# A change to a kernel

A Trainium2 kernel in Tile for eight cores. Each change is traced through the code before it is run; then its result is given, and at the end why.

## The reference

~~~python
import math
import jax, jax.numpy as jnp
from jax import lax
import numpy as np
D_MODEL = 1024
BATCH = 1
SEQ = 256
DEPTH = 1
D_MIX = D_MODEL
ATTN_WIDTH = D_MIX // 2
CONV_WIDTH = D_MIX - ATTN_WIDTH
N_HEADS = 8
HEAD_DIM = ATTN_WIDTH // N_HEADS
CONV_KERNEL = 31
MOBA_BLOCK = 256
MOBA_TOPK = 3
Q_CHUNK = 64
ROPE_THETA = 10000.0
D_FF = -(-8 * D_MODEL // (3 * 256)) * 256
EPS = 1e-6
D_IN = 3 * ATTN_WIDTH + 2 * CONV_WIDTH
kernel_name = "hymba_conformer_moba_swiglu"
def rms_norm(x, g):
    xf = x.astype(jnp.float32)
    y = xf * lax.rsqrt(jnp.mean(xf * xf, axis=-1, keepdims=True) + EPS)
    return (y * g.astype(jnp.float32)).astype(x.dtype)
def layer_norm(x, g, b):
    xf = x.astype(jnp.float32)
    mu = jnp.mean(xf, axis=-1, keepdims=True)
    var = jnp.mean(jnp.square(xf - mu), axis=-1, keepdims=True)
    y = (xf - mu) * lax.rsqrt(var + EPS)
    return (y * g.astype(jnp.float32) + b.astype(jnp.float32)).astype(x.dtype)
def rope_tables(seq_len):
    pos = jnp.arange(seq_len, dtype=jnp.float32)
    inv_freq = ROPE_THETA ** (-jnp.arange(0, HEAD_DIM, 2, dtype=jnp.float32) / HEAD_DIM)
    ang = pos[:, None] * inv_freq[None, :]
    ang = jnp.concatenate([ang, ang], axis=-1)
    return jnp.cos(ang)[:, None, :], jnp.sin(ang)[:, None, :]
def apply_rope(x, cos, sin):
    xf = x.astype(jnp.float32)
    x1, x2 = jnp.split(xf, 2, axis=-1)
    rot = jnp.concatenate([-x2, x1], axis=-1)
    return (xf * cos + rot * sin).astype(x.dtype)
def moba_attention(q, k, v):
    B, H, S, Dh = q.shape
    n_blocks = -(-S // MOBA_BLOCK)
    pad = n_blocks * MOBA_BLOCK - S
    kp = jnp.pad(k, ((0, 0), (0, 0), (0, pad), (0, 0)))
    vp = jnp.pad(v, ((0, 0), (0, 0), (0, pad), (0, 0)))
    kb = kp.reshape(B, H, n_blocks, MOBA_BLOCK, Dh)
    vb = vp.reshape(B, H, n_blocks, MOBA_BLOCK, Dh)
    k_mean = jnp.mean(kb.astype(jnp.float32), axis=3)
    topk = min(MOBA_TOPK, n_blocks)
    scale = HEAD_DIM ** -0.5
    b_idx = jnp.arange(B)[:, None, None, None]
    h_idx = jnp.arange(H)[None, :, None, None]
    key_off = jnp.arange(MOBA_BLOCK)
    block_ids = jnp.arange(n_blocks)
    n_chunks = S // Q_CHUNK
    def chunk_fn(c):
        start = c * Q_CHUNK
        qc = lax.dynamic_slice_in_dim(q, start, Q_CHUNK, axis=2)
        q_pos = start + jnp.arange(Q_CHUNK)
        own = start // MOBA_BLOCK
        gate = jnp.einsum('bhqd,bhnd->bhqn', qc.astype(jnp.float32), k_mean)
        gate = jnp.where((block_ids < own)[None, None, None, :], gate, -jnp.inf)
        _, top_idx = lax.top_k(gate, topk)
        sel_valid = top_idx < own
        k_sel = kb[b_idx, h_idx, top_idx]
        v_sel = vb[b_idx, h_idx, top_idx]
        s_sel = jnp.einsum('bhqd,bhqnkd->bhqnk', qc, k_sel).astype(jnp.float32) * scale
        s_sel = jnp.where(sel_valid[..., None], s_sel, -jnp.inf)
        s_sel = s_sel.reshape(B, H, Q_CHUNK, topk * MOBA_BLOCK)
        k_own = lax.dynamic_slice_in_dim(kp, own * MOBA_BLOCK, MOBA_BLOCK, axis=2)
        v_own = lax.dynamic_slice_in_dim(vp, own * MOBA_BLOCK, MOBA_BLOCK, axis=2)
        s_own = jnp.einsum('bhqd,bhkd->bhqk', qc, k_own).astype(jnp.float32) * scale
        own_pos = own * MOBA_BLOCK + key_off
        s_own = jnp.where((own_pos[None, :] <= q_pos[:, None])[None, None], s_own, -jnp.inf)
        p = jax.nn.softmax(jnp.concatenate([s_own, s_sel], axis=-1), axis=-1)
        p_own = p[..., :MOBA_BLOCK].astype(v.dtype)
        p_sel = p[..., MOBA_BLOCK:].reshape(B, H, Q_CHUNK, topk, MOBA_BLOCK).astype(v.dtype)
        out = (jnp.einsum('bhqk,bhkd->bhqd', p_own, v_own)
               + jnp.einsum('bhqnk,bhqnkd->bhqd', p_sel, v_sel))
        return out
    outs = lax.map(chunk_fn, jnp.arange(n_chunks))
    return outs.transpose(1, 2, 0, 3, 4).reshape(B, H, S, Dh)
def conformer_conv(u, glu_b, dw_w, dw_b, ln_g, ln_b):
    u = u + glu_b.astype(u.dtype)
    a, g = jnp.split(u, 2, axis=-1)
    h = a * jax.nn.sigmoid(g)
    h = jnp.pad(h, ((0, 0), (CONV_KERNEL - 1, 0), (0, 0)))
    h = lax.conv_general_dilated(
        h, dw_w[:, None, :].astype(h.dtype), window_strides=(1,), padding='VALID',
        dimension_numbers=('NWC', 'WIO', 'NWC'), feature_group_count=CONV_WIDTH)
    h = h + dw_b.astype(h.dtype)
    h = layer_norm(h, ln_g, ln_b)
    return jax.nn.silu(h)
def setup_float32(seed: int = 0) -> dict:
    key = jax.random.key(0)
    ks = jax.random.split(key, 16)
    f32 = jnp.float32
    L = DEPTH
    def nrm(k, shape, scale):
        return jax.random.normal(k, shape, f32) * scale
    return {
        "x": jax.random.normal(ks[0], (BATCH, SEQ, D_MODEL), f32),
        "norm1_g": 1.0 + nrm(ks[1], (L, D_MODEL), 0.02),
        "w_in": nrm(ks[2], (L, D_MODEL, D_IN), D_MODEL ** -0.5),
        "glu_b": nrm(ks[3], (L, 2 * CONV_WIDTH), 0.02),
        "q_norm_g": 1.0 + nrm(ks[4], (L, HEAD_DIM), 0.02),
        "k_norm_g": 1.0 + nrm(ks[5], (L, HEAD_DIM), 0.02),
        "dw_w": nrm(ks[6], (L, CONV_KERNEL, CONV_WIDTH), CONV_KERNEL ** -0.5),
        "dw_b": nrm(ks[7], (L, CONV_WIDTH), 0.02),
        "conv_ln_g": 1.0 + nrm(ks[8], (L, CONV_WIDTH), 0.02),
        "conv_ln_b": nrm(ks[9], (L, CONV_WIDTH), 0.02),
        "w_out": nrm(ks[10], (L, D_MIX, D_MODEL), D_MIX ** -0.5),
        "norm2_g": 1.0 + nrm(ks[11], (L, D_MODEL), 0.02),
        "w_gate": nrm(ks[12], (L, D_MODEL, D_FF), D_MODEL ** -0.5),
        "w_up": nrm(ks[13], (L, D_MODEL, D_FF), D_MODEL ** -0.5),
        "w_down": nrm(ks[14], (L, D_FF, D_MODEL), D_FF ** -0.5),
    }
def reference_float32(x, norm1_g, w_in, glu_b, q_norm_g, k_norm_g, dw_w, dw_b, conv_ln_g,
              conv_ln_b, w_out, norm2_g, w_gate, w_up, w_down):
    B, S, _ = x.shape
    cos, sin = rope_tables(S)
    for l in range(DEPTH):
        h = rms_norm(x, norm1_g[l])
        proj = h @ w_in[l]
        q, k, v, u = jnp.split(proj, [ATTN_WIDTH, 2 * ATTN_WIDTH, 3 * ATTN_WIDTH], axis=-1)
        q = q.reshape(B, S, N_HEADS, HEAD_DIM)
        k = k.reshape(B, S, N_HEADS, HEAD_DIM)
        v = v.reshape(B, S, N_HEADS, HEAD_DIM)
        q = apply_rope(rms_norm(q, q_norm_g[l]), cos, sin)
        k = apply_rope(rms_norm(k, k_norm_g[l]), cos, sin)
        attn = moba_attention(q.transpose(0, 2, 1, 3), k.transpose(0, 2, 1, 3),
                              v.transpose(0, 2, 1, 3))
        attn = attn.transpose(0, 2, 1, 3).reshape(B, S, ATTN_WIDTH)
        conv = conformer_conv(u, glu_b[l], dw_w[l], dw_b[l], conv_ln_g[l], conv_ln_b[l])
        x = x + jnp.concatenate([attn, conv], axis=-1) @ w_out[l]
        h = rms_norm(x, norm2_g[l])
        x = x + (jax.nn.silu(h @ w_gate[l]) * (h @ w_up[l])) @ w_down[l]
    return x
_drawn_inputs = setup_float32
def setup_float32(seed=0):
    import zlib
    import numpy as np
    out = dict(_drawn_inputs(seed))
    spreads = {}
    factors = {'norm1_g': 4.977,
     'glu_b': 6.43,
     'q_norm_g': 8.0,
     'k_norm_g': 8.0,
     'dw_b': 9.299,
     'conv_ln_g': 19.186,
     'conv_ln_b': 19.161,
     'norm2_g': 4.096}
    for name, (base, spread) in spreads.items():
        noise = np.random.default_rng([zlib.crc32(name.encode()), seed]).standard_normal(out[name].shape)
        drawn = base * np.exp(spread * noise) if base else spread * noise
        out[name] = __import__('jax').numpy.asarray(drawn.astype(out[name].dtype))
    for name, factor in factors.items():
        out[name] = (out[name] * factor).astype(out[name].dtype)
    return out
def setup_inputs():
    return {k: jnp.asarray(v).astype(jnp.bfloat16) for k, v in setup_float32(0).items()}
def reference(**inputs):
    out = reference_float32(**{k: v.astype(jnp.float32) for k, v in inputs.items()})
    return jax.tree.map(lambda v: v.astype(jnp.bfloat16), out)
~~~

## The kernel

This version passes the check below.

~~~python
import numpy as np
from concourse import mybir
import concourse.bass as bass
F32 = mybir.dt.float32
BF = mybir.dt.bfloat16
ALU = mybir.AluOpType
ACTF = mybir.ActivationFunctionType
AX = mybir.AxisListType
G = [list(range(8))]
ALLAX = ("core_a", "core_b", "hbm")
def input_shard_spec():
    return {
        "w_out": (None, None, ALLAX),
        "w_gate": (None, None, ALLAX),
        "w_up": (None, None, ALLAX),
        "w_down": (None, None, ALLAX),
        "dw_w": (None, None, ALLAX),
        "dw_b": (None, ALLAX),
        "conv_ln_g": (None, ALLAX),
        "conv_ln_b": (None, ALLAX),
        "norm2_g": (None, ALLAX),
    }
def _consts():
    pos = np.arange(256, dtype=np.float32)
    inv = (10000.0 ** (-np.arange(0, 64, 2, dtype=np.float32) / 64)).astype(np.float32)
    ang = pos[:, None] * inv[None, :]
    cos, sin = np.cos(ang), np.sin(ang)
    tab = np.stack([cos, -sin, sin], 1).reshape(2, 128, 3, 32).transpose(1, 0, 2, 3)
    return tab.reshape(128, 192)
def kernel(tc, ins, outs):
    nc = tc.nc
    cs_d = nc.inline_tensor(_consts(), name="c_cs")
    x = ins["x"][0]
    out = outs[0][0]
    w_in = ins["w_in"][0]
    sync = mybir.DependencyInfo(mybir.DependencyClass.Sync, mybir.DependencyReason.DATA)
    def after(later, earlier):
        tc.add_manual_dep(later.ins, earlier.ins.name, sync, reason="load placement")
    with tc.sbuf_pool(name="sb", bufs=1) as sb, tc.psum_pool(name="ps", bufs=1) as ps, \
            nc.allow_non_contiguous_dma(reason="column slices"):
        T = lambda shape, dt, name: sb.tile(shape, dt, name=name)
        def P(shape, dt, name, tag):
            return ps.tile(shape, dt, name=name, tag=tag, bufs=4 if tag == "mm" else 2)
        stg = [T([128, 9, 2], F32, f"stg{t}") for t in range(2)]
        SP = ((0, 64), (64, 64), (128, 128))
        mix = [T([128, 8, n], BF, f"mix{q}") for q, (_, n) in enumerate(SP)]
        h2 = [T([128, 8, 128], BF, f"h2_{t}") for t in range(2)]
        s2g = [T([128, 8, 1], F32, f"s2g{t}") for t in range(2)]
        ag = [[T([128, w, 128], BF, f"ag{t}{f}") for f, w in enumerate((8, 8, 6))] for t in range(2)]
        y = [T([128, 8, 128], BF, f"y{t}") for t in range(2)]
        shared = stg + s2g + mix + h2 + ag[0] + ag[1] + y
        xh = [T([128, 2, 512], BF, f"xh{c}") for c in range(2)]
        g1n = T([8, 128], BF, "g1n")
        win = [T([128, 8, 64], BF, f"win{b}") for b in range(5)]
        cs = T([128, 192], F32, "cs")
        gqk = T([128, 2, 64], BF, "gqk")
        dwn = T([31, 64], BF, "dwn")
        glun = T([2, 64], BF, "glun")
        dwbn = T([1, 64], BF, "dwbn")
        lnn = T([2, 64], BF, "lnn")
        g2n = T([1, 128], BF, "g2n")
        x_own = T([128, 2, 128], BF, "x_own")
        wout = T([128, 8, 128], BF, "wout")
        wg = T([128, 8, 352], BF, "wg")
        wu = T([128, 8, 352], BF, "wu")
        wd = T([128, 22, 128], BF, "wd")
        xr = x.rearrange("(t p) f -> p t f", p=128)
        wv = w_in.rearrange("(k p) (b f) -> p k b f", p=128, f=512)
        with tc.manual_schedule(), \
                tc.collective(replica_groups=G, shared_outs=[t[:] for t in shared], sems=15) as cc:
            *sem_st, sem_h0, sem_y0, sem_ya, sem_y1 = cc.sems
            sem_st, sem_q = sem_st[0:2], sem_st[2:]
            sem_m, sem_h, sem_s, sem_f = sem_q[0:3], sem_q[3:5], sem_q[5:3:-1], sem_q[6:9]
            def loads(items):
                done, todo, group = {}, [], []
                for k, (eng, tile, o, i) in enumerate(items):
                    if not isinstance(eng, tuple):
                        if group:
                            done[(s, 16 * len(group))] = group
                        s, group = tc.alloc_semaphore(f"ld_{tile.name}"), []
                    group.append(tile[:])
                    todo.append((eng[0] if isinstance(eng, tuple) else eng, o, i, s))
                done[(s, 16 * len(group))] = group
                with tc.tile_critical(done=done):
                    for eng, o, i, s in todo:
                        eng.dma_start(out=o, in_=i).then_inc(s, 16)
            def gather(dst, src, sem, pattern="R p f -> S p R f", **sizes):
                inc = cc.remote_dma_broadcast_einops(dst, src, remote_sem=sem, repeat=pattern, strict_dest=False,
                                                      sizes=sizes or None)
                cc.wait_inc(sem, inc, acquire=[dst])
            dum = T([128, 512], BF, "dum")
            nc.vector.memset(dum[:], 0.0)
            junk = T([1, 4], F32, "junk")
            nc.scalar.preload_act_table(ACTF.Exp)
            nc.scalar.dma_start(out=g1n[:], in_=ins["norm1_g"][0].rearrange("(k f) -> k f", f=128))
            for c in range(2):
                nc.sync.dma_start(out=xh[c][:], in_=xr[:, :, c * 512:(c + 1) * 512])
            nc.sync.dma_start(out=dwn[:], in_=ins["dw_w"][0])
            apid = nc.scalar.partition_id()
            for b in (4, 3):
                nc.scalar.dma_start(out=win[b][:], in_=wv[:, :, b, bass.ds(apid * 64, 64)])
            spid = nc.sync.partition_id()
            glu2 = ins["glu_b"][0].rearrange("(u f) -> u f", u=2)[:, bass.ds(spid * 64, 64)]
            wl = [(nc.sync, win[b], win[b][:], wv[:, :, b, bass.ds(spid * 64, 64)]) for b in range(3)]
            nc.sync.dma_start(out=glun[:], in_=glu2)
            nc.sync.dma_start(out=win[1][:], in_=wv[:, :, 1, bass.ds(spid * 64, 64)])
            loads(wl[0:1] + [((nc.sync,), dwbn, dwbn[:], ins["dw_b"][:, :])] + wl[2:3])
            nc.sync.dma_start(out=g2n[:], in_=ins["norm2_g"][:, :])
            for i, n in enumerate(("conv_ln_g", "conv_ln_b")):
                nc.sync.dma_start(out=lnn[i:i + 1, :], in_=ins[n][:, :])
            onesf = T([128, 128], F32, "ones")
            nc.gpsimd.memset(onesf[:], 1.0)
            ident = T([128, 128], BF, "ident")
            nc.gpsimd.affine_select(out=ident[:], in_=onesf[:], pattern=[[-1, 128]], compare_op=ALU.is_equal,
                                    fill=0.0, base=0, channel_multiplier=1)
            nc.gpsimd.dma_start(out=cs[:], in_=cs_d[:, :])
            for i, n in enumerate(("q_norm_g", "k_norm_g")):
                nc.gpsimd.dma_start(out=gqk[:, i, :], in_=ins[n][0].partition_broadcast(128))
            mask = T([128, 256], BF, "mask")
            nc.vector.memset(mask[:], 0.0)
            nc.gpsimd.affine_select(out=mask[:, 128:256], in_=mask[:, 0:128], pattern=[[-1, 128]],
                                    compare_op=ALU.is_ge, fill=-1e30, base=0, channel_multiplier=1)
            hsh = T([128, 288], BF, "hsh")
            nc.vector.memset(hsh[:, 0:30], 0.0)
            nc.vector.memset(hsh[:, 285:288], 0.0)
            for t in range(2):
                nc.vector.memset(stg[t][:, 8, 0:1], 0.0)
                nc.vector.memset(stg[t][:, 8, 1:2], 1e-6 / (2 ** 18 if t else 1))
            mhalf = T([128, 4], F32, "mhalf")
            nc.vector.memset(mhalf[:], -0.5)
            onecb = T([128, 1], BF, "onecb")
            nc.vector.memset(onecb[:], 1.0)
            onesr = T([1, 128], BF, "onesr")
            nc.vector.memset(onesr[:], 1.0)
            identf = T([128, 128], F32, "identf")
            nc.vector.tensor_copy(identf[:], ident[:])
            ident2 = T([128, 64], BF, "ident2")
            for h in range(2):
                hs = slice(64 * h, 64 * h + 64)
                nc.vector.tensor_copy(ident2[hs, :], ident[hs, hs])
            eps8 = T([128, 8], F32, "eps8")
            nc.vector.memset(eps8[:], 1e-6 / 8)
            warm = [0]
            def dummies(n, wp=None, tag="sm"):
                if wp is None:
                    warm[0] += 1
                    wp = P([128, 512], F32, f"warm{warm[0]}", tag)[:]
                for _ in range(n):
                    nc.tensor.matmul(wp, lhsT=dum[:, 0:128], rhs=dum[:, 0:wp.shape[-1]], start=True, stop=True)
            nc.sync.dma_start(out=x_own[:], in_=xr[:, :, bass.ds(spid * 128, 128)])
            wov = ins["w_out"][0].rearrange("(s r p) f -> s p r f", s=2, p=64)
            for s in range(2):
                nc.sync.dma_start(out=wout[64 * s:64 * s + 64], in_=wov[s])
            wgv = ins["w_gate"][0].rearrange("(k p) f -> p k f", p=128)
            wuv = ins["w_up"][0].rearrange("(k p) f -> p k f", p=128)
            nc.sync.dma_start(out=wg[:, 0:2], in_=wgv[:, 0:2])
            w0 = P([128, 512], F32, "w0", "mm")[:]
            dummies(5, w0)
            ssx = T([128, 2, 2], F32, "ssx")
            sqj = T([128, 2, 512], BF, "sqj")
            sqk = T([128, 2, 512], BF, "sqk")
            def squares(c):
                nc.scalar.activation(out=sqj[:, c], in_=xh[c][:, 0, :], func=ACTF.Square, scale=1.0 / 32,
                                     accum_out=ssx[:, 0, c:c + 1])
                nc.vector.scalar_tensor_tensor(out=sqk[:, c], in0=xh[c][:, 1, :], scalar=1.0 / 1024, in1=xh[c][:, 1, :],
                                               op0=ALU.mult, op1=ALU.mult, accum_out=ssx[:, 1, c:c + 1])
            g1p = P([128, 8], BF, "g1p", "sm")
            nc.tensor.transpose(g1p[:], g1n[:], ident[0:8, 0:8])
            sc1 = T([128, 8], F32, "sc1")
            xgT = T([128, 8, 256], BF, "xgT")
            xts = {}
            def xT(k):
                xts[k] = P([128, 2, 128], BF, f"xt{k}", {2: "sm", 3: "mm", 4: "mm", 5: "mm", 7: "sm"}.get(k, "xt"))[:]
                for t in range(2):
                    nc.tensor.transpose(xts[k][:, t, :], xh[k // 4][:, t, (k % 4) * 128:(k % 4) * 128 + 128], ident[:])
            def xev(k, eng):
                src = xts[k].rearrange("p t f -> p (t f)")
                if eng == "v":
                    nc.vector.tensor_scalar(out=xgT[:, k, :], in0=src, scalar1=sc1[:, k:k + 1], scalar2=None,
                                            op0=ALU.mult)
                else:
                    nc.scalar.activation(out=xgT[:, k, :], in_=src, func=ACTF.Copy, scale=sc1[:, k:k + 1])
            v1t = P([128, 16], F32, "v1t", "sm")
            v1p = v1t[:]
            squares(0)
            nc.vector.tensor_copy(sc1[:], g1p[:])
            xT(0)
            dummies(1, w0)
            for h in range(2):
                hs = slice(64 * h, 64 * h + 64)
                nc.tensor.matmul(v1t[hs, :], lhsT=dwn[:], rhs=ident[0:31, h:h + 31:2], start=True, stop=True)
            xT(1)
            xT(2)
            squares(1)
            xev(0, "v")
            sc2 = T([128, 16], F32, "sc2")
            nc.vector.tensor_scalar(out=sc2[:], in0=v1p, scalar1=0.5, scalar2=None, op0=ALU.mult)
            msx = T([128, 2], F32, "msx")
            nc.vector.scalar_tensor_tensor(out=msx[:], in0=ssx[:, :, 0], scalar=1e-6, in1=ssx[:, :, 1], op0=ALU.add,
                                           op1=ALU.add)
            rsx = T([128, 2], F32, "rsx")
            nc.gpsimd.tensor_tensor(out=rsx[:], in0=msx[:], in1=mhalf[:, 0:2], op=ALU.pow)
            dg = T([128, 16, 64], BF, "dg")
            def taps(eng, j0, j1):
                sh = [128, j1 - j0, 64]
                eng.tensor_tensor(out=dg[:, j0:j1], in0=ident2[:].unsqueeze(1).to_broadcast(sh),
                                  in1=sc2[:, j0:j1].unsqueeze(2).to_broadcast(sh), op=ALU.mult)
            xT(3)
            xev(1, "v")
            xT(4)
            xT(5)
            xev(2, "s")
            xev(3, "s")
            taps(nc.gpsimd, 5, 16)
            xT(6)
            xT(7)
            xev(4, "v")
            xev(5, "s")
            xev(6, "v")
            xev(7, "s")
            taps(nc.vector, 0, 5)
            rbp = P([128, 128], F32, "rbp", "sm")
            rbc = T([128, 128], F32, "rbc")
            ga = {u: P([128, 128], F32, f"ga{u}", "mm")[:] for u in (4, 3)}
            def glu(u, k):
                for t in range(2):
                    nc.tensor.matmul(ga[u][64 * t:64 * t + 64, :], lhsT=win[u][:, k, :],
                                     rhs=xgT[:, k, t * 128:(t + 1) * 128], start=(k == 0), stop=(k == 7))
            for k in range(5):
                glu(4, k)
            for t in range(2):
                nc.tensor.matmul(rbp[64 * t:64 * t + 64, :], lhsT=rsx[:, t:t + 1].to_broadcast([128, 64]),
                                 rhs=identf[:], start=True, stop=True)
            glu(4, 5)
            glu(4, 6)
            glu(4, 7)
            v1q = P([128, 2], F32, "v1q", "sm")
            for h in range(2):
                nc.tensor.matmul(v1q[64 * h:64 * h + 64, :], lhsT=glun[:], rhs=ident[0:2, 0:2], start=True, stop=True)
            for k in range(8):
                glu(3, k)
            nc.vector.tensor_copy(rbc[:], rbp[:])
            hgg, glb = (T([128, 1], F32, n) for n in ("hgg", "glb"))
            nc.scalar.mul(hgg[:], v1q[:, 1:2], 0.5)
            nc.scalar.copy(glb[:], v1q[:, 0:1])
            gsv = T([128, 128], F32, "gsv")
            nc.vector.tensor_tensor(out=gsv[:], in0=ga[4], in1=rbc[:], op=ALU.mult)
            th = T([128, 128], F32, "th")
            nc.scalar.activation(out=th[:], in_=gsv[:], func=ACTF.Tanh, scale=0.5, bias=hgg[:])
            asv = T([128, 128], F32, "asv")
            nc.vector.tensor_tensor(out=asv[:], in0=ga[3], in1=rbc[:], op=ALU.mult)
            th1 = T([128, 128], F32, "th1")
            nc.vector.tensor_scalar(out=th1[:], in0=th[:], scalar1=1.0, scalar2=None, op0=ALU.add)
            for t, o in ((0, 30), (1, 157)):
                hs = slice(64 * t, 64 * t + 64)
                nc.vector.scalar_tensor_tensor(out=hsh[hs, o:o + 128], in0=asv[hs], scalar=glb[hs], in1=th1[hs],
                                               op0=ALU.add, op1=ALU.mult)
            nc.vector.tensor_copy(hsh[64:128, 29:157], hsh[0:64, 30:158])
            nc.vector.tensor_copy(hsh[0:64, 158:286], hsh[64:128, 157:285])
            At = T([128, 2, 4, 32], F32, "At")
            Bt = T([128, 2, 2, 2, 32], F32, "Bt")
            tabs = cs[:, 0:192].rearrange("p (t c d) -> p t c d", t=2, c=3)
            g4 = gqk.rearrange("p i (s d) -> p (i s) d", s=2)
            nc.gpsimd.tensor_tensor(out=At[:], in0=tabs[:, :, 0, :].unsqueeze(2).to_broadcast([128, 2, 4, 32]),
                                    in1=g4.unsqueeze(1).to_broadcast([128, 2, 4, 32]), op=ALU.mult)
            for s in range(2):
                nc.gpsimd.tensor_tensor(out=Bt[:, :, :, s, :],
                                        in0=tabs[:, :, 1 + s, :].unsqueeze(2).to_broadcast([128, 2, 2, 32]),
                                        in1=gqk[:, :, 32 - 32 * s:64 - 32 * s].unsqueeze(1).to_broadcast([128, 2, 2, 32]),
                                        op=ALU.mult)
            qk = {i: P([128, 2, 64], F32, f"qk{i}", "mm")[:] for i in (1, 0)}
            for i in (1, 0):
                for t in range(2):
                    for k in range(8):
                        nc.tensor.matmul(qk[i][:, t, :], lhsT=xgT[:, k, t * 128:(t + 1) * 128], rhs=win[i][:, k, :],
                                         start=(k == 0), stop=(k == 7))
            v_ps = {}
            def value(t):
                v_ps[t] = P([128, 64], F32, f"v_ps{t}", "mm")[:]
                for k in range(8):
                    nc.tensor.matmul(v_ps[t], lhsT=xgT[:, k, t * 128:(t + 1) * 128], rhs=win[2][:, k, :],
                                     start=(k == 0), stop=(k == 7))
            s_ps = [P([128, 256], F32, f"s{t}", "mm") for t in range(2)]
            for t in range(2):
                n = 128 * (t + 1)
                nc.tensor.matmul(s_ps[t][:, 0:n], lhsT=ident[:], rhs=mask[:, 256 - n:256], start=True, stop=False)
            cv = [P([128, 64], F32, f"cv{t}", "xt")[:] for t in range(2)]
            for t in range(2):
                nc.tensor.matmul(cv[t], lhsT=onesr[:], rhs=dwbn[:], start=True, stop=False)
            for t in range(2):
                for j in range(16):
                    op = nc.tensor.matmul(cv[t], lhsT=hsh[:, 2 * j + 128 * t:2 * j + 128 * t + 128], rhs=dg[:, j, :],
                                          start=False, stop=(j == 15))
                    if j == (13, 15)[t]:
                        cvi = op
                for w, src, k0, k1 in (((wg, wgv, 2, 4),), ((wg, wgv, 4, 8), (wu, wuv, 0, 7)))[t]:
                    ld = nc.sync.dma_start(out=w[:, k0:k1], in_=src[:, k0:k1])
                    after(ld, cvi)
            sqd = T([128, 64], F32, "sqd")
            ssq = T([128, 2, 2], F32, "ssq")
            m1 = T([128, 2, 2, 64], F32, "m1")
            m2 = T([128, 2, 2, 2, 32], F32, "m2")
            m2f = m2[:].rearrange("p t i s d -> p t i (s d)")
            y4 = T([128, 2, 2], F32, "y4")
            r4 = T([128, 2, 2], F32, "r4")
            rk = T([128, 2, 64], F32, "rk")
            qkb = T([128, 2, 2, 64], BF, "qkb")
            def qk_squares(i):
                for t in range(2):
                    nc.scalar.activation(out=sqd[:], in_=qk[i][:, t, :], func=ACTF.Square, accum_out=ssq[:, i, t:t + 1])
            def qk_norm(i):
                return nc.vector.scalar_tensor_tensor(out=y4[:, i, :], in0=msx[:], scalar=64e-6, in1=ssq[:, i, :],
                                                      op0=ALU.mult, op1=ALU.add)
            def qk_pow(i):
                nc.gpsimd.tensor_tensor(out=r4[:, i, :], in0=y4[:, i, :], in1=mhalf[:, 0:2], op=ALU.pow)
            def rope_cos(i):
                return nc.vector.tensor_tensor(out=m1[:, :, i, :], in0=qk[i],
                                               in1=At[:, :, 2 * i:2 * i + 2, :].rearrange("p t s d -> p t (s d)"),
                                               op=ALU.mult)
            def rope_sin(i):
                qkh = qk[i].rearrange("p t (s d) -> p t s d", s=2)
                for s_ in range(2):
                    op = nc.vector.tensor_tensor(out=m2[:, :, i, s_, :], in0=qkh[:, :, 1 - s_, :],
                                                 in1=Bt[:, :, i, s_, :], op=ALU.mult)
                return op
            qk_squares(1)
            qk_squares(0)
            qk_norm(1)
            qk_pow(1)
            rope_cos(1)
            rope_sin(1)
            rope_cos(0)
            nc.vector.tensor_tensor(out=rk[:], in0=m1[:, :, 1, :], in1=m2f[:, :, 1, :], op=ALU.add)
            rope_sin(0)
            s4 = T([128, 2, 2], F32, "s4")
            csq = T([128, 2, 64], F32, "csq")
            cvs = T([128, 2, 64], F32, "cvs")
            for t in range(2):
                nc.scalar.activation(out=cvs[:, t, :], in_=cv[t], func=ACTF.Copy, scale=1.0 / 512,
                                     accum_out=s4[:, t, 0:1])
                nc.scalar.activation(out=csq[:, t, :], in_=cv[t], func=ACTF.Square,
                                           scale=512.0 ** -0.5 / (512.0 if t else 1.0),
                                           accum_out=s4[:, t, 1:2])
                gather(stg[t][:, 0:8], s4[:, t, :], sem_st[t])
            for t in range(2):
                nc.vector.tensor_scalar(out=qkb[:, t, 1, :], in0=rk[:, t, :], scalar1=r4[:, 1, t:t + 1], scalar2=8.0,
                                        op0=ALU.mult, op1=ALU.mult)
                nc.vector.tensor_tensor(out=qkb[:, t, 0, :], in0=m1[:, t, 0, :], in1=m2f[:, t, 0, :], op=ALU.add)
                if t == 0:
                    qk_norm(0)
                    qk_pow(0)
            wdv = ins["w_down"][0].rearrange("(r c) f -> r c f", r=8)
            def down_load(f):
                j0, w = ((0, 8), (8, 8), (16, 6))[f]
                return nc.sync.dma_start(
                    out=wd[:, j0:j0 + w],
                    in_=wdv[:, 16 * j0:16 * (j0 + w)].rearrange("r (q j) f -> r q j f", j=w))
            v_sb = T([128, 2, 64], BF, "v_sb")
            qkT = [T([64, 2, 128], BF, f"qkT{t}") for t in range(2)]
            value(0)
            v2p = P([128, 4], F32, "v2p", "sm")
            nc.tensor.matmul(v2p[64:128, 0:2], lhsT=lnn[:], rhs=ident[0:2, 0:2], start=True, stop=True)
            nc.tensor.matmul(v2p[:, 3:4], lhsT=g2n[:], rhs=ident[0:1, 0:1], start=True, stop=True)
            hln = T([128, 2], F32, "hln")
            nc.scalar.mul(hln[64:128, :], v2p[64:128, 0:2], 0.5)
            g2 = T([128, 1], F32, "g2")
            nc.scalar.copy(g2[:], v2p[:, 3:4])
            for t in range(2):
                tq = P([64, 2, 128], BF, f"tq{t}", "sm")
                for i in range(2):
                    nc.tensor.transpose(tq[:, i, :], qkb[:, t, i, :], ident[:])
                nc.scalar.copy(qkT[t][:], tq[:])
            for t in range(2):
                for u in range(t + 1):
                    nc.tensor.matmul(s_ps[t][:, u * 128:u * 128 + 128], lhsT=qkT[t][:, 0, :], rhs=qkT[u][:, 1, :],
                                     start=False, stop=(u == t))
            value(1)
            nm = T([128, 2], F32, "nm")
            bs = T([128, 2], F32, "bs")
            smx = T([128, 2], F32, "smx")
            rc = T([128, 2], BF, "rc")
            pe = T([128, 3, 128], BF, "pe")
            pev = lambda tl, t: tl[:, t:2 * t + 1, :].rearrange("p b f -> p (b f)")
            def rowmax(t):
                nc.vector.tensor_reduce(out=nm[:, t:t + 1], in_=s_ps[t][:, 0:128 * (t + 1)], axis=AX.X, op=ALU.max,
                                        negate=True)
            def bias(t):
                nc.vector.tensor_tensor(out=bs[:, t:t + 1], in0=nm[:, t:t + 1], in1=r4[:, 0, t:t + 1], op=ALU.mult)
            def expo(t):
                nc.scalar.activation(out=pev(pe, t), in_=s_ps[t][:, 0:128 * (t + 1)], func=ACTF.Exp,
                                     scale=r4[:, 0, t:t + 1], bias=bs[:, t:t + 1], accum_out=smx[:, t:t + 1])
            mus = T([128, 2, 2], F32, "mus")
            ve = T([128, 2], F32, "ve")
            rl = T([128, 2], F32, "rl")
            m1s = T([128, 1], F32, "m1s")
            def moments(t):
                nc.vector.tensor_reduce(out=mus[:, t, :], in_=stg[t][:].rearrange("p r a -> p a r"), axis=AX.X, op=ALU.add)
            def variance(t, m):
                nc.vector.scalar_tensor_tensor(out=ve[:, t:t + 1], in0=m, scalar=m, in1=mus[:, t, 1:2],
                                               op0=ALU.mult, op1=ALU.subtract, reverse1=True)
                nc.gpsimd.tensor_tensor(out=rl[:, t:t + 1], in0=ve[:, t:t + 1], in1=mhalf[:, 0:1], op=ALU.pow)
            moments(0)
            nc.vector.tensor_scalar(out=v_sb[:, 0, :], in0=v_ps[0], scalar1=rsx[:, 0:1], scalar2=None, op0=ALU.mult)
            variance(0, mus[:, 0, 0:1])
            moments(1)
            rowmax(0)
            nc.scalar.mul(m1s[:], mus[:, 1, 0:1], 1.0 / 512)
            z = T([128, 2, 64], BF, "z")
            zA, zB = ([P([128, 128], F32, f"z{n}{t}", ("sm", "xt")[t]) for t in range(2)] for n in "AB")
            pt = T([128, 3, 128], BF, "pt")
            tz = T([128, 2, 128], F32, "tz")
            yh = T([128, 2, 128], F32, "yh")
            co = T([128, 2, 128], BF, "co")
            at_sb = T([64, 2, 128], BF, "at_sb")
            H = slice(64, 128)
            def zT(t):
                for zz in (zB, zA):
                    nc.tensor.matmul(zz[t][64:128, :], lhsT=z[:, t, :], rhs=ident[:], start=True, stop=True)
            def tanh(t):
                nc.scalar.activation(out=tz[H, t, :], in_=zA[t][H, :], func=ACTF.Tanh, scale=hln[H, 0:1],
                                     bias=hln[H, 1:2])
            def affine(t):
                nc.vector.tensor_scalar(out=yh[H, t, :], in0=zB[t][H, :], scalar1=hln[H, 0:1], scalar2=hln[H, 1:2],
                                        op0=ALU.mult, op1=ALU.add)
            def conv_out(t):
                return nc.vector.scalar_tensor_tensor(out=co[H, t, :], in0=tz[H, t, :], scalar=1.0, in1=yh[H, t, :],
                                                      op0=ALU.add, op1=ALU.mult)
            def probs(t):
                ptp = [P([128, 128], BF, f"ptp{t}{b}", "mm") for b in range(t + 1)]
                for b in range(t + 1):
                    nc.tensor.transpose(ptp[b][:], pe[:, t + b, :], ident[:])
                return ptp
            at = {}
            def attend(t):
                at[t] = P([64, 128], F32, f"attn{t}", "mm")[:]
                for b in range(t + 1):
                    nc.tensor.matmul(at[t], lhsT=v_sb[:, b, :], rhs=pt[:, t + b, :], start=(b == 0), stop=(b == t))
            rcb = T([64, 2, 128], F32, "rcb")
            def recip(t):
                with nc.allow_low_precision(reason="the divided values are rounded to bf16 as well"):
                    nc.vector.reciprocal(rc[:, t:t + 1], smx[:, t:t + 1])
            def spread(t, copy):
                rcp = P([64, 128], F32, f"rcp{t}", "mm")
                nc.tensor.matmul(rcp[:], lhsT=rc[:, t:t + 1].to_broadcast([128, 64]), rhs=ident[:], start=True, stop=True)
                return lambda: copy(rcb[:, t, :], rcp[:])
            def ratio(t):
                nc.vector.tensor_tensor(out=at_sb[:, t, :], in0=at[t], in1=rcb[:, t, :], op=ALU.mult)
            def norm(t):
                eng, src, mean = (nc.gpsimd, cvs[:, 1, :], m1s[:]) if t else (nc.vector, cv[0], mus[:, 0, 0:1])
                eng.tensor_scalar(out=z[:, t, :], in0=src, scalar1=mean, scalar2=rl[:, t:t + 1], op0=ALU.subtract,
                                  op1=ALU.mult)
            def part(q):
                p0, n = SP[q]
                return slice(p0 % 128, p0 % 128 + n), p0 // 128
            xo = [P([128, n], F32, f"xo{q}", "mm" if q == 2 else "sm")[:] for q, (_, n) in enumerate(SP)]
            def own(q):
                nc.tensor.matmul(xo[q], lhsT=x_own[:, part(q)[1], :], rhs=ident[:, part(q)[0]], start=True, stop=False)
            variance(1, m1s[:])
            bias(0)
            expo(0)
            norm(0)
            norm(1)
            rowmax(1)
            dummies(1, zB[0][:])
            dummies(1, zA[0][:])
            zT(0)
            ptp0 = probs(0)
            recip(0)
            bias(1)
            tanh(0)
            expo(1)
            spread0 = spread(0, nc.vector.tensor_copy)
            nc.scalar.activation(out=v_sb[:, 1, :], in_=v_ps[1], func=ACTF.Copy, scale=rsx[:, 1:2])
            affine(0)
            nc.vector.tensor_copy(pt[:, 0, :], ptp0[0][:])
            dummies(3, zA[1][:])
            attend(0)
            spread0()
            ld = nc.sync.dma_start(out=wu[:, 7:8], in_=wuv[:, 7:8])
            after(ld, conv_out(0))
            ratio(0)
            zT(1)
            ptp1 = probs(1)
            recip(1)
            own(0)
            own(1)
            tanh(1)
            spread1 = spread(1, nc.scalar.copy)
            nc.scalar.copy(pt[:, 1, :], ptp1[0][:])
            affine(1)
            nc.vector.tensor_copy(pt[:, 2, :], ptp1[1][:])
            spread1()
            conv_out(1)
            nc.vector.tensor_copy(junk[:, 2:3], rcb[0:1, 1, 0:1])
            attend(1)
            dummies(2, zA[1][:])
            ratio(1)
            def pos(tile, q):
                p0, n = SP[q]
                return tile[:, p0 // 128, p0 % 128:p0 % 128 + n]
            def mix_send(q, conv):
                src = pos(co[H] if conv else at_sb, q)
                inc = cc.remote_dma_broadcast_einops(mix[q][H if conv else slice(0, 64)], src, remote_sem=sem_m[q],
                                                     repeat="R p f -> S p R f", strict_dest=False)
                if not conv:
                    cc.wait_inc(sem_m[q], 2 * inc, acquire=[mix[q][:]])
            mix_send(0, True)
            mix_send(0, False)
            mix_send(1, True)
            mix_send(1, False)
            mix_send(2, True)
            mix_send(2, False)
            x2g = T([128, 2, 128], BF, "x2g")
            x2s = T([128, 2, 128], BF, "x2s")
            x2b = T([128, 2, 128], BF, "x2b")
            s2 = T([128, 2], F32, "s2")
            def norm2(t):
                sp2 = P([128, 1], F32, f"sp2{t}", "sm" if t else "xt")
                nc.tensor.matmul(sp2[:], lhsT=x2s[:, t, :], rhs=onecb[:], start=True, stop=True)
                op = nc.vector.tensor_copy(s2[:, t:t + 1], sp2[:])
                inc = cc.remote_dma_broadcast_einops(s2g[t][:], s2[:, t:t + 1], remote_sem=sem_s[t],
                                                     repeat="R p f -> S p R f", strict_dest=False)
                cc.wait_inc(sem_s[t], (1 + t) * inc, acquire=[s2g[t][:]] + [h2[1][:]] * t)
                return op
            x2n = T([128, 2, 128], F32, "x2n")
            def residual(t):
                xn = P([128, 128], F32, f"xn{t}", "mm" if t else "sm")
                nc.tensor.matmul(xn[:], lhsT=x2b[:, t, :], rhs=ident[:], start=True, stop=True)
                nc.scalar.copy(x2n[:, t, :], xn[:])
            def project(q, mid=None):
                for r in range(8):
                    nc.tensor.matmul(xo[q], lhsT=wout[:, r, :], rhs=mix[q][:, r, :], start=False, stop=(r == 7))
                    if r == 0 and mid:
                        mid()
                op = nc.vector.tensor_scalar(out=pos(x2g, q), in0=xo[q], scalar1=g2[:], scalar2=None, op0=ALU.mult)
                if q == 1:
                    after(down_load(0), op)
                half = part(q)[1]
                sem = sem_h[half] if q else sem_h0
                inc = cc.remote_dma_broadcast_einops(h2[half][:, :, part(q)[0]], pos(x2g, q), remote_sem=sem,
                                                     repeat="R p f -> S p R f", strict_dest=False)
                if q < 2:
                    cc.wait_inc(sem, inc, acquire=[h2[half][:, :, part(q)[0]]])
                nc.scalar.activation(out=pos(x2s, q), in_=xo[q], func=ACTF.Square)
            project(0)
            project(1)
            nc.scalar.activation(out=junk[:, 1:2], in_=tz[64:65, 1, 0:1], func=ACTF.Silu)
            own(2)
            dummies(2, tag="mm")
            def first():
                norm2(0)
                for q in range(2):
                    nc.vector.tensor_copy(pos(x2b, q), xo[q])
            project(2, first)
            nc.scalar.copy(pos(x2b, 2), xo[2])
            FF = ((0, 8), (8, 8), (16, 6))
            gup, agi = {}, {}
            sil = T([128, 2, 96], F32, "sil")
            act = T([128, 2, 96], BF, "act")
            actT = T([128, 2, 3, 128], BF, "actT")
            r2 = T([128, 2], F32, "r2")
            def gu(t, c, a, mid=None, at=5):
                j0, w = FF[c]
                p = P([128, 128], F32, f"gu{t}{c}{a}", "mm" if c else "xt")
                gup[t, c, a] = p[:, 0:16 * w]
                for h in range(2 if (t, c, a) == (0, 0, 0) else 0):
                    ns = slice(64 * h, 64 * h + 64)
                    if h:
                        residual(0)
                    for r in range(8):
                        nc.tensor.matmul(p[:, ns], lhsT=wg[:, r, 0:128], rhs=h2[0][:, r, ns], start=(r == 0), stop=(r == 7))
                for r in range(8 if (t, c, a) != (0, 0, 0) else 0):
                    l, m = h2[t][:, r, :], (wg, wu)[a][:, r, 16 * j0:16 * (j0 + w)]
                    if c < 2:
                        l, m = m, l
                    nc.tensor.matmul(gup[t, c, a], lhsT=l, rhs=m, start=(r == 0), stop=(r == 7))
                    if r == at and mid:
                        mid()
            r2h = T([128, 2], BF, "r2h")
            r2b = T([128, 2, 128], F32, "r2b")
            def row_spread(t):
                rp = P([128, 128], F32, f"r2p{t}", "sm")
                nc.tensor.matmul(rp[:], lhsT=r2h[:, t:t + 1].to_broadcast([128, 128]), rhs=ident[:], start=True, stop=True)
                nc.vector.tensor_copy(r2b[:, t, :], rp[:])
            gs, us, sg = (T([128, 2, 2, 128], F32, n) for n in ("gs", "us", "sg"))
            def gate(t, f):
                nc.vector.tensor_tensor(out=gs[:, t, f, :], in0=gup[t, f, 0], in1=r2b[:, t, :], op=ALU.mult)
                nc.scalar.activation(out=sg[:, t, f, :], in_=gs[:, t, f, :], func=ACTF.Silu)
            def up(t, f):
                nc.vector.tensor_tensor(out=us[:, t, f, :], in0=gup[t, f, 1], in1=r2b[:, t, :], op=ALU.mult)
            def join(t, f):
                nc.vector.tensor_tensor(out=actT[:, t, f, :], in0=us[:, t, f, :], in1=sg[:, t, f, :], op=ALU.mult)
                send(t, f)
            def last(t):
                o, a = sil[:, t, :], act[:, t, :]
                nc.scalar.activation(out=o, in_=gup[t, 2, 0], func=ACTF.Silu, scale=r2[:, t:t + 1])
                nc.vector.scalar_tensor_tensor(out=a, in0=gup[t, 2, 1], scalar=r2[:, t:t + 1], in1=o, op0=ALU.mult,
                                               op1=ALU.mult)
            def turn(t):
                tp = P([128, 128], BF, f"tp{t}", "sm")
                nc.tensor.transpose(tp[0:96, :], act[:, t, :], ident[:])
                nc.vector.tensor_copy(actT[0:96, t, 2, :], tp[0:96, :])
                send(t, 2)
            def send(t, f):
                w = FF[f][1]
                sem = sem_f[0] if t == 0 else sem_f[1 + f // 2]
                agi[sem] = agi.get(sem, 0) + cc.remote_dma_broadcast_einops(
                    ag[t][f][:], actT[0:16 * w, t, f, :], remote_sem=sem, repeat="R (q j) f -> S (R q) j f",
                    sizes=dict(q=16, j=w), strict_dest=False)
                if (t, f) == (0, 2):
                    cc.wait_inc(sem, agi[sem], acquire=[a[:] for a in ag[0]])
                elif t == 1 and f:
                    cc.wait_inc(sem, agi[sem], acquire=[a[:] for a in (ag[1][0:2] if f == 1 else ag[1][2:])])
            def down(t, f, mid=None):
                if f == 0:
                    dn[t] = P([128, 128], F32, f"dn{t}", "xt")[:]
                j0, w = FF[f]
                for j in range(w):
                    if j == 5 and mid:
                        mid()
                    nc.tensor.matmul(dn[t], lhsT=ag[t][f][:, j, :], rhs=wd[:, j0 + j, :], start=(j0 + j == 0),
                                     stop=(j0 + j == 21))
            dn = {}
            ob = T([128, 2, 128], BF, "ob")
            ms2 = T([128, 2], F32, "ms2")
            ms8 = T([128, 2, 8], F32, "ms8")
            def row_scale(t):
                op = nc.vector.scalar_tensor_tensor(out=ms8[:, t, :], in0=s2g[t][:].rearrange("p r o -> p (r o)"),
                                               scalar=1.0 / 1024, in1=eps8[:], op0=ALU.mult, op1=ALU.add,
                                               accum_out=ms2[:, t:t + 1])
                if t == 0:
                    after(down_load(1), op)
                nc.gpsimd.tensor_tensor(out=r2h[:, t:t + 1], in0=ms2[:, t:t + 1], in1=mhalf[:, 0:1], op=ALU.pow)
            def row_exact(t):
                nc.gpsimd.tensor_tensor(out=r2[:, t:t + 1], in0=ms2[:, t:t + 1], in1=mhalf[:, 0:1], op=ALU.pow)
            def late():
                s2i = norm2(1)
                after(down_load(2), s2i)
            row_scale(0)
            row_exact(0)
            gu(0, 0, 0)
            gu(0, 0, 1, late, 6)
            gu(0, 1, 0, lambda: row_spread(0), 3)
            gate(0, 0)
            up(0, 0)
            gate(0, 1)
            join(0, 0)
            row_scale(1)
            gu(0, 1, 1)
            up(0, 1)
            join(0, 1)
            gu(0, 2, 0)
            gu(0, 2, 1)
            last(0)
            gu(1, 0, 0)
            row_exact(1)
            gu(1, 0, 1, lambda: row_spread(1), 2)
            gate(1, 0)
            gu(1, 1, 0, lambda: turn(0), 0)
            up(1, 0)
            gate(1, 1)
            join(1, 0)
            gu(1, 1, 1)
            up(1, 1)
            join(1, 1)
            gu(1, 2, 0)
            gu(1, 2, 1)
            last(1)
            down(0, 0)
            down(0, 1, lambda: turn(1))
            residual(1)
            down(0, 2)
            nc.vector.tensor_tensor(out=ob[:, 0, :], in0=dn[0], in1=x2n[:, 0, :], op=ALU.add)
            gather(y[0][:], ob[:, 0, :], sem_y0)
            nc.sync.dma_start(out=out[0:128, :], in_=y[0][:].rearrange("p r f -> p (r f)"))
            nc.vector.tensor_copy(junk[:, 3:4], x2n[0:1, 1, 0:1])
            for f in range(3):
                down(1, f)
            nc.vector.tensor_tensor(out=ob[:, 1, :], in0=dn[1], in1=x2n[:, 1, :], op=ALU.add)
            for u, sem in enumerate((sem_ya, sem_y1)):
                us = slice(64 * u, 64 * u + 64)
                gather(y[1][us], ob[us, 1, :], sem)
            for u in range(2):
                us = slice(64 * u, 64 * u + 64)
                (nc.sync if u else nc.gpsimd).dma_start(out=out[128 + 64 * u:192 + 64 * u, :], in_=y[1][us].rearrange("p r f -> p (r f)"))
~~~

## The check

Each version is built for the chip and then run in the instruction-level simulator with its race detector on. The run must end, and the outputs must be finite and agree with the reference within bounds. A version can fail by a data race, a semaphore race, a deadlock, NaN or inf, wrong values, a read of memory that it has not written, or a refusal by the build. The simulator fills memory that was never written with NaN and refuses most reads of bytes that still belong to an earlier tile. Tile gives a tile its slot at its first write; tiles of one tag take their slots in the order in which the code first writes them, while other ready work may be reordered; a deadlock over slots is found when the kernel is built.

## Change 1, to the kernel above

~~~diff
--- before.py
+++ after.py
@@ -446,7 +446,7 @@
             def ratio(t):
                 nc.vector.tensor_tensor(out=at_sb[:, t, :], in0=at[t], in1=rcb[:, t, :], op=ALU.mult)
             def norm(t):
-                eng, src, mean = (nc.gpsimd, cvs[:, 1, :], m1s[:]) if t else (nc.vector, cv[0], mus[:, 0, 0:1])
+                eng, src, mean = (nc.gpsimd, cvs[:, t, :], m1s[:] if t else mus[:, 0, 0:1])
                 eng.tensor_scalar(out=z[:, t, :], in0=src, scalar1=mean, scalar2=rl[:, t:t + 1], op0=ALU.subtract,
                                   op1=ALU.mult)
             def part(q):
@@ -455,10 +455,10 @@
             xo = [P([128, n], F32, f"xo{q}", "mm" if q == 2 else "sm")[:] for q, (_, n) in enumerate(SP)]
             def own(q):
                 nc.tensor.matmul(xo[q], lhsT=x_own[:, part(q)[1], :], rhs=ident[:, part(q)[0]], start=True, stop=False)
+            norm(0)
             variance(1, m1s[:])
             bias(0)
             expo(0)
-            norm(0)
             norm(1)
             rowmax(1)
             dummies(1, zB[0][:])
~~~

### Trace

1. The hunks in diff order.
 - Hunk 1, `norm(t)`: the engine becomes GpSimd for both `t`. The source for `t=0` changes from PSUM `cv[0]` (tag "xt") to SBUF `cvs[:, 0, :]`. The mean for `t=0` stays `mus[:, 0, 0:1]`. The output `z[:, 0, :]` and the scale `rl[:, 0:1]` are unchanged.
 - Hunk 2: `norm(0)` moves from after `expo(0)` to before `variance(1, m1s[:])`. No tile, tag or semaphore of the collective is altered.

2. Parsing of the new tuple. `(nc.gpsimd, cvs[:, t, :], m1s[:] if t else mus[:, 0, 0:1])` is a three-element tuple, because the conditional binds only within the last element. For `t=0` it gives (gpsimd, `cvs[:, 0, :]`, `mus[:, 0, 0:1]`); for `t=1` it gives (gpsimd, `cvs[:, 1, :]`, `m1s[:]`), as before. This closes.

3. Operand legality. Is any PSUM operand left on GpSimd? The Trainium skill's PSUM page says GpSimd cannot touch PSUM. `cvs`, `mus`, `rl` and `z` all come from `T(...)`, which is `sb.tile`, so all are SBUF. The shapes are [128, 64] with two [128, 1] F32 scalars, the same form as `norm(1)`. This closes as legal.

4. Writers before the read.
 - `cvs[:, 0, :]` is written by the ScalarE Copy in the `s4` loop at `t=0`.
 - `mus[:, 0, :]` is written by `moments(0)`.
 - `rl[:, 0:1]` is written by the GpSimd pow in `variance(0, mus[:, 0, 0:1])`.
 
 All three precede the moved `norm(0)` in the code. The pow and `norm(0)` are neighbours on GpSimd; both work over all 128 partitions, and Tile tracks the dependency on `rl`. No unwritten read arises.

5. Could the move create a cycle? GpSimd order is now pow for `rl[:, 0]`, `norm(0)`, pow for `rl[:, 1]`, `norm(1)`. `norm(0)` needs only the items in step 4. The second pow needs `ve[:, 1]` from VectorE, which needs `m1s` from ScalarE and `mus[:, 1]`. None of these waits on `z[:, 0]`. The first consumer of `z[:, 0]` is `zT(0)`, later in the code. The VectorE queue loses one instruction that waited for `rl[:, 0]`. No cycle.

6. PSUM slots of tag "xt". `zA[1]` and `zB[1]` are later tiles of that tag, after `cv[0]` and `cv[1]`. The last readers of `cv[0]` are now the ScalarE Copy and Square, both earlier than the removed VectorE read. The slot is released sooner, so no wait is added and no bank is shared in a new way.

7. Scale of the new source, for `t=1` first. The Copy is `out=cvs[:, t, :], ... scale=1.0 / 512`, so `cvs` holds c/512. `mus[:, 1, 0]` is the sum of these over eight ranks, the mean μ. `m1s` multiplies it by 1/512, giving μ/512. The Square has an extra 1/512 for `t=1`, so its sum is E[c²]/512², and the epsilon in `stg[1][:, 8, 1:2]` is `1e-6 / (2 ** 18)`. Hence `rl[:, 1]` = 512/σ and z = (c/512 − μ/512)·512/σ = (c − μ)/σ. Consistent.

8. The same for `t=0`. Is there a matching factor anywhere? The Square scale is `512.0 ** -0.5 / (512.0 if t else 1.0)`, so the sum is E[c²] unscaled. The epsilon is `1e-6 / 1`. `variance(0, mus[:, 0, 0:1])` uses m = μ, giving `ve` = E[c²] + 1e-6 − μ² and `rl[:, 0]` = 1/σ. The old line took `cv[0]` = c and produced (c − μ)/σ. The new line takes c/512 and produces (c/512 − μ)/σ. Neither the mean nor `rl` carries the factor 512, and the diff touches neither the Square scale, the epsilon nor `m1s`.

9. Does the error reach the output? With c = μ + σ the correct z is 1; the new z is about (μ + σ)/512σ − μ/σ. The variation across channels shrinks 512 times, leaving a row offset of roughly −μ/σ. `zT(0)` transposes it. `tanh(0)` and `affine(0)` multiply by `hln`, half a layer-norm gain that the setup scales by 19.186, and add a bias scaled by 19.161. `conv_out(0)` goes to `mix[0]` and `mix[1]`, then through `wout` into rows 0 to 127. The layer-norm term of half of the mixed channels is practically lost there, far beyond rounding.

10. Finiteness. `rl[:, 0]` is computed as before, and the new z is small. Tanh and the products stay bounded, so no NaN or inf follows.

11. Weighing. Ordering, memory, slots and legality close. The missing factor of 512 for the first row tile is certain on every schedule and is the only fault found. The forecast is a run that ends with finite outputs that disagree with the reference.

Verdict before the run: it gives wrong values (chance of passing: 2 in 100).

### Result

The version gave wrong values.

~~~text
AssertionError: relative error 7.996317e-01 > 2e-2
assert 0.7996317369988579 < 0.02
~~~

## Trying a fix

Step 8 found this fault: the relative error 7.996317e-01 > 2e-2 fits its missing 512 in `norm(0)`. The repair here gives `cvs[:, 0, :]` the unscaled scale of `mus[:, 0, 0:1]` and `rl[:, 0:1]`; recopying `cv[0]` leaves the gathered sums alone.

~~~diff
--- before.py
+++ after.py
@@ -343,4 +343,6 @@
                                            accum_out=s4[:, t, 1:2])
                 gather(stg[t][:, 0:8], s4[:, t, :], sem_st[t])
+                if t == 0:
+                    nc.scalar.copy(cvs[:, 0, :], cv[0])
             for t in range(2):
                 nc.vector.tensor_scalar(out=qkb[:, t, 1, :], in0=rk[:, t, :], scalar1=r4[:, 1, t:t + 1], scalar2=8.0,
~~~

`norm(0)` stays early on GpSimd and now reads c, so z is (c - mean) times `rl[:, 0:1]`, as before the change. The second write of `cvs[:, 0, :]` follows the first on ScalarE, and Tile orders both it and the GpSimd read. It needs no new tile. The slot of `cv[0]` is held for one more read, ahead of the first write of `zA[1]` or `zB[1]`. The moved instruction never reached a passing run, which leaves a small doubt. Chance of passing: 94 in 100.

The patched version passed the check.

The run confirms that the missing factor was the only fault the check finds; the patched version was not run on a chip. The patch cures it and keeps `norm(0)` early on GpSimd with an SBUF source. It costs one more ScalarE copy, for which `norm(0)` must wait, and the scaled values of the first copy go unused. Another place to mend is the first tile's Square scale, epsilon and mean, set as for `t=1`.

## Why change 1 failed

The subtraction in `norm` needs source and mean in one unit, and `rl` must be the reciprocal of the deviation in that unit. The rule is plain arithmetic on the printed lines. Before the change the first tile met it by reading `cv[0]` from PSUM, so the scaled `cvs[:, 0, :]` had no reader. A chip would compute the same wrong values, since the arithmetic stands in the code.

The trace in hindsight. The forecast was right, and steps 7 and 8 decided it; both hold when recounted. The run's finite relative error agrees with step 10. The message names no race, refusal or deadlock, and the patched version, with `norm(0)` still moved and on GpSimd, passes the check; both fit steps 3 to 6, though neither tests the chip.

To carry over. When a normalisation is switched to a scaled copy of its source, check that the mean, the second moment, the epsilon and the reciprocal root for that same tile carry the matching factor; a sibling tile that does may have had its constants set for it alone.
